# A change to a kernel

A Trainium2 kernel in Tile for eight cores. Each change is traced through the code before it is run; then its result is given, and at the end why.

## The inputs

From the reference program:

~~~python
D_MODEL = 1024
BATCH = 1
SEQ = 2048
DEPTH = 1
CHUNK = 64
N_MIXERS = 4
HEAD_DIM = 64
N_HEADS = D_MODEL // HEAD_DIM
MIX_WIDTH = N_HEADS * HEAD_DIM
A_KV_HEADS = 2
A_WINDOW = 128
A_WINDOW_CHUNKS = A_WINDOW // CHUNK
B_QBLOCK = 128
C_KERNEL = 31
C_CHANNELS = MIX_WIDTH
D_PREV_CHUNKS = 8
D_BAND = D_PREV_CHUNKS + 1
D_MAX_REL = 128
D_REL_SIZE = (CHUNK - 1) + D_MAX_REL + 1
N_MEM = 256
MEM_HEADS = 4
MEM_WIDTH = MEM_HEADS * HEAD_DIM
BRANCH_WIDTH = MIX_WIDTH + MEM_WIDTH
EPS = 1e-6
NEG = -1e30
A_IN = N_HEADS * HEAD_DIM + 2 * A_KV_HEADS * HEAD_DIM
B_IN = 3 * MIX_WIDTH + N_HEADS
C_IN = 2 * C_CHANNELS
D_IN = 3 * MIX_WIDTH
MIXER_IN = (A_IN, B_IN, C_IN, D_IN)
kernel_name = 'hybrid_streaming_encoder_block'
_drawn_inputs = setup_float32
def setup_float32(seed: int = 0) -> dict:
    key = jax.random.key(0)
    ks = jax.random.split(key, 26)
    f32 = jnp.float32
    def nrm(k, shape, scale):
        return jax.random.normal(k, shape, f32) * scale
    def gain(k, shape):
        return 1.0 + 0.1 * jax.random.normal(k, shape, f32)
    nA, nB, nC, nD = (len(range(m, DEPTH, N_MIXERS)) for m in range(N_MIXERS))
    def cols(m):
        return MIXER_IN[m] + MEM_WIDTH + BRANCH_WIDTH
    return {
        'x': nrm(ks[0], (BATCH, SEQ, D_MODEL), 1.0),
        'mem': nrm(ks[1], (BATCH, N_MEM, D_MODEL), 1.0),
        'norm_g': gain(ks[2], (DEPTH, D_MODEL)),
        'mem_q_norm_g': gain(ks[3], (DEPTH, HEAD_DIM)),
        'w_out': nrm(ks[4], (DEPTH, BRANCH_WIDTH, D_MODEL), BRANCH_WIDTH ** -0.5),
        'a_w_in': nrm(ks[5], (nA, D_MODEL, cols(0)), D_MODEL ** -0.5),
        'a_q_norm_g': gain(ks[6], (nA, HEAD_DIM)),
        'a_k_norm_g': gain(ks[7], (nA, HEAD_DIM)),
        'a_sink': nrm(ks[8], (nA, N_HEADS), 0.5),
        'b_w_in': nrm(ks[9], (nB, D_MODEL, cols(1)), D_MODEL ** -0.5),
        'b_f_bias': 1.0 + 0.5 * jax.random.normal(ks[10], (nB, N_HEADS), f32),
        'b_q_norm_g': gain(ks[11], (nB, HEAD_DIM)),
        'b_k_norm_g': gain(ks[12], (nB, HEAD_DIM)),
        'c_w_in': nrm(ks[13], (nC, D_MODEL, cols(2)), D_MODEL ** -0.5),
        'c_pw_bias': nrm(ks[14], (nC, 2 * C_CHANNELS), 0.02),
        'c_dw_w': nrm(ks[15], (nC, C_KERNEL, C_CHANNELS), C_KERNEL ** -0.5),
        'c_dw_bias': nrm(ks[16], (nC, C_CHANNELS), 0.02),
        'c_ln_g': gain(ks[17], (nC, C_CHANNELS)),
        'c_ln_b': nrm(ks[18], (nC, C_CHANNELS), 0.02),
        'd_w_in': nrm(ks[19], (nD, D_MODEL, cols(3)), D_MODEL ** -0.5),
        'd_q_norm_g': gain(ks[20], (nD, HEAD_DIM)),
        'd_k_norm_g': gain(ks[21], (nD, HEAD_DIM)),
        'd_rel_bias': nrm(ks[22], (nD, N_HEADS, D_REL_SIZE), 0.5),
        'mem_norm_g': gain(ks[23], (D_MODEL,)),
        'mem_w_kv': nrm(ks[24], (D_MODEL, 2 * MEM_WIDTH), D_MODEL ** -0.5),
        'mem_k_norm_g': gain(ks[25], (HEAD_DIM,)),
    }
def setup_float32(seed=0):
    import zlib
    import numpy as np
    out = dict(_drawn_inputs(seed))
    spreads = {}
    factors = {'mem_q_norm_g': 8.0,
     'a_q_norm_g': 4.417,
     'a_k_norm_g': 4.775,
     'a_sink': 64.0,
     'mem_norm_g': 8.0,
     'mem_k_norm_g': 8.0}
    for name, (base, spread) in spreads.items():
        noise = np.random.default_rng([zlib.crc32(name.encode()), seed]).standard_normal(out[name].shape)
        drawn = base * np.exp(spread * noise) if base else spread * noise
        out[name] = __import__('jax').numpy.asarray(drawn.astype(out[name].dtype))
    for name, factor in factors.items():
        out[name] = (out[name] * factor).astype(out[name].dtype)
    return out
def setup_inputs():
    return {k: jnp.asarray(v).astype(jnp.bfloat16) for k, v in setup_float32(0).items()}
~~~

## The kernel

This version passes the check below. Lines that stand in the diff are not repeated here, as marked.

~~~python
import ml_dtypes
import numpy as np
import concourse.bass as bass
from concourse import mybir
from concourse.libnrt import (
    PhysicalAddress,
    get_dma_mask_from_physical,
    logical_to_physical_core_id,
)
F32 = mybir.dt.float32
BF = mybir.dt.bfloat16
HF = mybir.dt.float16
AF = mybir.ActivationFunctionType
OP = mybir.AluOpType
# ... lines 15 to 20 stand in the diff
    bf = ml_dtypes.bfloat16
    ident = np.eye(128, dtype=np.float32).astype(bf)
    slopes = 2.0 ** (-8.0 * np.arange(1, 17, dtype=np.float64) / 16)
    diag = np.zeros((64, 16, 64), np.float32)
    for h in range(16):
        diag[np.arange(64), h, np.arange(64)] = -slopes[h]
    q = np.arange(64)[:, None]
    j = np.arange(64)[None, :]
    prev, own = (q + 64 - j).astype(np.float32), np.abs(q - j).astype(np.float32)
    dist = np.zeros((8, 64, 2, 4, 128), np.float32)
    for n in range(4):
        lo, hi = (own, prev) if n % 2 == 0 else (prev, own)
        dist[:, :, :, n, :64] = lo[None, :, None, :]
        dist[:, :, :, n, 64:] = hi[None, :, None, :]
    dist[0, :, :, 0, 64:] = 1e30
    return (
        ident,
        diag.reshape(64, 1024).astype(bf),
        dist.reshape(512, 1024).astype(bf),
    )
def kernel(tc, ins, outs):
    nc = tc.nc
    ident_np, diag_np, dist_np = _tables()
    ident_d = nc.inline_tensor(ident_np, name="ident_t")
    diag_d = nc.inline_tensor(diag_np, name="diag_t")
    dist_d = nc.inline_tensor(dist_np, name="dist_t")
    x2 = ins["x"][0]
    w_in = ins["a_w_in"][0].rearrange("(kb p) c -> p kb c", p=128)
    w_out = ins["w_out"][0].rearrange("(kb p) c -> p kb c", p=128)
    mem2 = ins["mem"][0]
    w_mem = ins["mem_w_kv"].rearrange("(kb p) c -> p kb c", p=128)
    out2 = outs[0][0]
    pid = nc.sync.partition_id()
# ... lines 54 to 94 stand in the diff
        mem_sb = cst.tile([128, 2, 1024], BF, name="mem_sb")
        qTd = cst.tile([128, 4, 16, 64], BF, name="qTd")
        kTd = cst.tile([128, 2, 4, 128], BF, name="kTd")
# ... lines 98 to 189 stand in the diff
            rr = sml.tile([128, 8], F32, name="hrr", tag="hrr")
            nc.scalar.activation(sq[r0:r1, 0 : heads * 64], ps[r0:r1, 0 : heads * 64], AF.Square)
            nc.vector.tensor_reduce(
                ss[r0:r1, 0:heads],
                sq[r0:r1, 0 : heads * 64].rearrange("p (h d) -> p h d", d=64),
                AX.X,
                OP.add,
            )
            nc.vector.tensor_scalar(
                ss[r0:r1, 0:heads], ss[r0:r1, 0:heads], 1.0 / 64, EPS, OP.mult, OP.add
            )
            nc.gpsimd.tensor_tensor(
                rr[r0:r1, 0:heads], ss[r0:r1, 0:heads], mhalf[r0:r1, 0:heads], OP.pow
            )
            return rr
        def hmul(dst, ps, rr):
            h = rr.shape[1]
            nc.vector.tensor_tensor(
                dst.rearrange("p (h d) -> p h d", d=64),
                ps.rearrange("p (h d) -> p h d", d=64),
# ... lines 210 to 217 stand in the diff
                hmul(kn[64:128, 0, :], ps[64:128, 0:128], rr[64:128, 0:2])
                nc.scalar.mul(V[64:128, 0, :], ps[64:128, 128:256], 0.5)
            else:
                tok_proj(ps[:], t, 1024, 1536)
                rr = head_rstd(ps, 0, 128, 8)
# ... lines 223 to 259 stand in the diff
                )
            for j in range(2):
                src = qps[j * 64 : j * 64 + 64, 0:512].rearrange("d (p c q) -> d c p q", p=4, c=2)
                dst = qTd[0:64, 2 * t : 2 * t + 2, 8 * g + j : 8 * g + 8 : 2, :]
                if j:
# ... lines 265 to 299 stand in the diff
                )
# ... lines 301 to 321 stand in the diff
                    nc.tensor.matmul(
                        ps[:, i * 256 : i * 256 + 256],
                        w[:, kb, lo : lo + 128],
                        xT[:, kb, 64:320],
                        start=kb == 0,
                        stop=kb == 7,
                    )
            th = wrk.tile([128, 512], F32, name="th", tag="th")
            nc.scalar.activation(th[:], ps[:], AF.Tanh, scale=0.5)
# ... lines 331 to 337 stand in the diff
            P = wrk.tile([128, k, width], BF, name=f"P{k}", tag="P")
            nc.vector.tensor_reduce(nm[:, 0:k], ps, AX.X, OP.max, negate=True)
            if sink_cols is not None:
                nc.vector.tensor_tensor(nm[:, 0:k], nm[:, 0:k], nsink[:, sink_cols], OP.min)
                es = sml.tile([128, 4], F32, name="es", tag="es")
                nc.vector.tensor_tensor(es[:, 0:k], nm[:, 0:k], sinkc[:, sink_cols], OP.add)
                nc.scalar.activation(es[:, 0:k], es[:, 0:k], AF.Exp)
            for i in range(k):
                nc.scalar.activation(
                    P[:, i, :], ps[:, i, :], AF.Exp, bias=nm[:, i : i + 1], accum_out=sm[:, i : i + 1]
                )
            if sink_cols is not None:
                nc.vector.tensor_tensor(sm[:, 0:k], sm[:, 0:k], es[:, 0:k], OP.add)
            nc.vector.reciprocal(sm[:, 0:k], sm[:, 0:k])
# ... lines 352 to 399 stand in the diff
                        nc.tensor.transpose(
                            pt[:, o : o + 128], P[:, t, kb * 128 : kb * 128 + 128], ident[:]
# ... lines 402 to 446 stand in the diff
                    tgt = PhysicalAddress.from_phys(
# ... lines 448 to 470 stand in the diff
                    inc = 0
                    for r in range(1, 8):
# ... lines 473 to 479 stand in the diff
~~~

## The check

Each version is built for the chip and then run in the instruction-level simulator with its race detector on. The run must end, and the outputs must be finite and agree with the reference within bounds. A version can fail by a data race, a semaphore race, a deadlock, NaN or inf, wrong values, a read of memory that it has not written, or a refusal by the build. The simulator fills memory that was never written with NaN and refuses most reads of bytes that still belong to an earlier tile. Tile gives a tile its slot at its first write; tiles of one tag take their slots in the order in which the code first writes them, while other ready work may be reordered; a deadlock over slots is found when the kernel is built.

## Change 1, to the kernel above

~~~diff
--- before.py
+++ after.py
@@ -15,6 +15,7 @@
 AX = mybir.AxisListType
 ET = mybir.EngineType
 EPS = 1e-6
+WARM = 16
 def input_shard_spec():
     return {}
 def _tables():
@@ -54,41 +55,31 @@
     from contextlib import ExitStack
     with ExitStack() as st:
         cst = st.enter_context(tc.tile_pool(name="cst", bufs=1))
-        wrk = st.enter_context(tc.tile_pool(name="wrk", bufs=2))
-        sml = st.enter_context(tc.tile_pool(name="sml", bufs=4))
-        pp = st.enter_context(tc.psum_pool(name="pp", bufs=3))
+        wrk = st.enter_context(tc.tile_pool(name="wrk", bufs=3))
+        sml = st.enter_context(tc.tile_pool(name="sml", bufs=6))
+        pp = st.enter_context(tc.psum_pool(name="pp", bufs=5))
         tp = st.enter_context(tc.psum_pool(name="tp", bufs=2))
-        ap_ = st.enter_context(tc.psum_pool(name="ap", bufs=2))
         yp = st.enter_context(tc.psum_pool(name="yp", bufs=1))
         recv = cst.tile([128, 2, 2, 8, 512], BF, name="recv")
         yo = cst.tile([128, 2, 2, 512], BF, name="yo")
+        ident = cst.tile([128, 128], BF, name="ident")
+        nc.scalar.dma_start(ident[:], ident_d[:, :])
+        gains = cst.tile([20, 128], BF, name="gains")
+        nc.scalar.dma_start(gains[0:8, :], ins["norm_g"][0].rearrange("(a b) -> a b", b=128))
+        nc.scalar.dma_start(gains[8:16, :], ins["mem_norm_g"].rearrange("(a b) -> a b", b=128))
+        sk = cst.tile([128, 16], BF, name="sk")
+        for i, nm in enumerate(("a_q_norm_g", "a_k_norm_g", "mem_q_norm_g", "mem_k_norm_g")):
+            src = (ins[nm] if nm == "mem_k_norm_g" else ins[nm][0]).rearrange("(a b) -> a b", a=1)
+            nc.scalar.dma_start(
+                gains[16 + i : 17 + i, :].rearrange("p (a b) -> p a b", a=2),
+                src.unsqueeze(1).to_broadcast([1, 2, 64]),
+            )
+        nc.scalar.dma_start(sk[:], ins["a_sink"][0:1, :].to_broadcast([128, 16]))
         x_sb = cst.tile([128, 2, 1024], BF, name="x_sb")
         xh_sb = cst.tile([64, 1024], BF, name="xh_sb")
-        nc.sync.dma_start(
-            x_sb[:], x2[bass.ds(pid * 256, 256), :].rearrange("(t p) c -> p t c", p=128)
-        )
+        for t in range(2):
+            nc.sync.dma_start(x_sb[:, t, :], x2[bass.ds(pid * 256 + t * 128, 128), :])
         nc.sync.dma_start(xh_sb[:], x2[bass.ds(((pid + 7) % 8) * 256 + 192, 64), :])
-        ident = cst.tile([128, 128], BF, name="ident")
-        nc.gpsimd.dma_start(ident[:], ident_d[:, :])
-        identh = cst.tile([128, 128], HF, name="identh")
-        nc.gpsimd.tensor_copy(identh[:], ident[:])
-        gains = cst.tile([16, 128], BF, name="gains")
-        nc.gpsimd.dma_start(
-            gains[0:8, :], ins["norm_g"][0].rearrange("(a b) -> a b", b=128)
-        )
-        nc.gpsimd.dma_start(
-            gains[8:16, :], ins["mem_norm_g"].rearrange("(a b) -> a b", b=128)
-        )
-        hg = cst.tile([128, 4], BF, name="hg")
-        for half in range(2):
-            for i, nm in enumerate(("a_q_norm_g", "a_k_norm_g", "mem_q_norm_g", "mem_k_norm_g")):
-                src = ins[nm] if nm == "mem_k_norm_g" else ins[nm][0]
-                nc.gpsimd.dma_start(
-                    hg[half * 64 : half * 64 + 64, i : i + 1],
-                    src.rearrange("(a b) -> a b", b=1),
-                )
-        sk = cst.tile([128, 16], BF, name="sk")
-        nc.gpsimd.dma_start(sk[:], ins["a_sink"][0:1, :].to_broadcast([128, 16]))
         w = cst.tile([128, 8, 2816], BF, name="w")
         wo = cst.tile([128, 10, 1024], BF, name="wo")
         wm = cst.tile([128, 8, 512], BF, name="wm")
@@ -98,92 +89,68 @@
         def load_w(lo, hi):
             nc.sync.dma_start(w[:, :, lo:hi], w_in[:, :, lo:hi])
         load_w(1024, 1536)
+        load_w(0, 512)
+        nc.sync.dma_start(
+            qTd[64:128, 0, :, :].rearrange("p a b -> p (a b)"), diag_d[:, :]
+        )
         nc.sync.dma_start(
             kTd[64:128, :, :, :].rearrange("p a b c -> p (a b c)"),
             dist_d[bass.ds(pid * 64, 64), :],
         )
-        nc.sync.dma_start(
-            qTd[64:128, 0, :, :].rearrange("p a b -> p (a b)"), diag_d[:, :]
-        )
-        load_w(0, 512)
         load_w(512, 1024)
+        load_w(1536, 2176)
+        load_w(2176, 2816)
         nc.sync.dma_start(mem_sb[:], mem2.rearrange("(t p) c -> p t c", p=128))
         nc.sync.dma_start(wm[:], w_mem[:, :, :])
-        load_w(1536, 2176)
-        load_w(2176, 2816)
         nc.sync.dma_start(wo[:, 0:5, :], w_out[:, 0:5, :])
         nc.sync.dma_start(wo[:, 5:10, :], w_out[:, 5:10, :])
         mhalf = cst.tile([128, 16], F32, name="mhalf")
         nc.gpsimd.memset(mhalf[:], -0.5)
-        for n in range(1, 4):
-            nc.gpsimd.tensor_copy(qTd[64:128, n, :, :], qTd[64:128, 0, :, :])
+        identh = cst.tile([128, 128], HF, name="identh")
+        nc.vector.tensor_copy(identh[:], ident[:])
+        scr = cst.tile([128, 512], BF, name="scr")
+        nc.gpsimd.memset(scr[:], 0.0)
+        gT = cst.tile([128, 20], F32, name="gT")
+        gqk = cst.tile([128, 2], F32, name="gqk")
         sinkc = cst.tile([128, 8], F32, name="sinkc")
-        nc.gpsimd.tensor_copy(sinkc[0:64, :], sk[0:64, 0:16:2])
-        nc.gpsimd.tensor_copy(sinkc[64:128, :], sk[64:128, 1:16:2])
         nsink = cst.tile([128, 8], F32, name="nsink")
-        nc.gpsimd.tensor_scalar(nsink[:], sinkc[:], -1.0, None, OP.mult)
-        gqk = cst.tile([128, 2], F32, name="gqk")
-        hgf = cst.tile([128, 4], F32, name="hgf")
-        nc.gpsimd.tensor_copy(hgf[:], hg[:])
-        for i in range(2):
-            nc.vector.scalar_tensor_tensor(
-                gqk[:, i : i + 1],
-                hgf[:, 2 * i : 2 * i + 1],
-                0.125,
-                hgf[:, 2 * i + 1 : 2 * i + 2],
-                OP.mult,
-                OP.mult,
-            )
-        gT_ps = tp.tile([128, 1024], BF, name="tp_t", tag="tp")
-        nc.tensor.transpose(gT_ps[:, 0:16], gains[:], ident[0:16, 0:16])
-        gT = cst.tile([128, 16], F32, name="gT")
-        nc.vector.tensor_copy(gT[:], gT_ps[:, 0:16])
-        def rstd_of(ss, n, scale, tag):
-            p = ss.shape[0]
-            ms = sml.tile([128, 16], F32, name=tag + "_ms", tag="ms")
-            o = sml.tile([128, 16], F32, name=tag + "_r", tag="rr")
-            return ms, o
-        def rstd(dst, ss, scale):
-            nc.vector.tensor_scalar(ss, ss, scale, EPS, OP.mult, OP.add)
-            nc.gpsimd.tensor_tensor(
-                dst, ss, mhalf[0 : ss.shape[0], 0 : ss.shape[1]]
-                if ss.shape[0] == 128 or True
-                else None, OP.pow
-            )
-        def norm_rows(src, rows, tag):
+        def bank(dt=F32):
+            return pp.tile([128, 512] if dt == F32 else [128, 1024], dt, name="pp_t", tag="pp")
+        def tbank(dt):
+            return tp.tile([128, 512] if dt == F32 else [128, 1024], dt, name="tp_t", tag="tp")
+        def rstd_rows(src, rows, tag, eng):
             junk = wrk.tile([128, 1024], BF, name="junk", tag="junk")
             ss = sml.tile([128, 1], F32, name=tag + "ss", tag="ss")
             r = sml.tile([128, 1], F32, name=tag + "r", tag="r")
-            nc.scalar.activation(
-                junk[0:rows, :], src, AF.Square, scale=1.0 / 32, accum_out=ss[0:rows, :]
-            )
+            if eng == "act":
+                nc.scalar.activation(
+                    junk[0:rows, :], src, AF.Square, scale=1.0 / 32, accum_out=ss[0:rows, :]
+                )
+            else:
+                nc.vector.scalar_tensor_tensor(
+                    junk[0:rows, :], src, 1.0 / 1024, src, OP.mult, OP.mult, accum_out=ss[0:rows, :]
+                )
             nc.vector.tensor_scalar(ss[0:rows, :], ss[0:rows, :], EPS, None, OP.add)
             nc.gpsimd.tensor_tensor(r[0:rows, :], ss[0:rows, :], mhalf[0:rows, 0:1], OP.pow)
-            xn = wrk.tile([128, 1024], HF, name=tag + "xn", tag=tag + "xn", bufs=1)
-            nc.vector.tensor_scalar(xn[0:rows, :], src, r[0:rows, :], None, OP.mult)
-            return xn
-        xn = [norm_rows(x_sb[:, t, :], 128, f"x{t}") for t in range(2)]
-        xnh = norm_rows(xh_sb[:], 64, "xh")
+            d = cst.tile([128, 128], HF, name=tag + "diag")
+            nc.vector.tensor_scalar(d[0:rows, 0:rows], identh[0:rows, 0:rows], r[0:rows, :], None, OP.mult)
+            return d
         xT = cst.tile([128, 8, 320], HF, name="xT")
-        for kb in range(8):
-            ps = tp.tile([128, 1024], HF, name="tp_t", tag="tp")
-            c = slice(kb * 128, kb * 128 + 128)
-            nc.tensor.transpose(ps[:, 64:192], xn[0][:, c], identh[:])
-            nc.tensor.transpose(ps[:, 192:320], xn[1][:, c], identh[:])
-            nc.tensor.transpose(ps[:, 0:64], xnh[0:64, c], identh[0:64, 0:64])
-            if kb % 2:
-                nc.scalar.activation(xT[:, kb, :], ps[:, 0:320], AF.Copy, scale=gT[:, kb : kb + 1])
-            else:
-                nc.vector.tensor_scalar(xT[:, kb, :], ps[:, 0:320], gT[:, kb : kb + 1], None, OP.mult)
-        def tok_proj(ps_ap, t, lo, hi):
-            cols = slice(0, 64) if t < 0 else slice(64 + t * 128, 192 + t * 128)
-            for kb in range(8):
-                nc.tensor.matmul(
-                    ps_ap, xT[:, kb, cols], w[:, kb, lo:hi], start=kb == 0, stop=kb == 7
-                )
+        mT = cst.tile([128, 8, 256], HF, name="mT")
         V = cst.tile([128, 4, 128], BF, name="V")
         kn = cst.tile([128, 3, 128], BF, name="kn")
         mqn = cst.tile([128, 2, 256], HF, name="mqn")
+        qn = cst.tile([128, 2, 2, 512], BF, name="qn")
+        mqT = cst.tile([128, 2, 256], HF, name="mqT")
+        mkn = cst.tile([128, 2, 256], HF, name="mkn")
+        mv = cst.tile([128, 2, 256], BF, name="mv")
+        mkT = cst.tile([128, 2, 256], HF, name="mkT")
+        sg = cst.tile([128, 10, 256], BF, name="sg")
+        ygT = cst.tile([128, 10, 256], BF, name="ygT")
+        def warm(n):
+            ps = yp.tile([128, 512], F32, name="y_ps", tag="yp")
+            for _ in range(n):
+                nc.tensor.matmul(ps[:], scr[:, 0:128], scr[:], start=True, stop=True)
         def head_rstd(ps, r0, r1, heads):
             sq = wrk.tile([128, 512], F32, name="sq", tag="sq")
             ss = sml.tile([128, 8], F32, name="hss", tag="hss")
@@ -210,8 +177,39 @@
                 rr.unsqueeze(2).to_broadcast([rr.shape[0], h, 64]),
                 OP.mult,
             )
-        for t in (-1, 0, 1):
-            ps = pp.tile([128, 512], F32, name="pp_t", tag="pp")
+        def tok_proj(ps_ap, t, lo, hi):
+            cols = slice(0, 64) if t < 0 else slice(64 + t * 128, 192 + t * 128)
+            for kb in range(8):
+                nc.tensor.matmul(
+                    ps_ap, xT[:, kb, cols], w[:, kb, lo:hi], start=kb == 0, stop=kb == 7
+                )
+        def gains_t():
+            ps = tbank(BF)
+            nc.tensor.transpose(ps[:, 0:20], gains[:], ident[0:20, 0:20])
+            nc.vector.tensor_copy(gT[:], ps[:, 0:20])
+            for i in range(2):
+                nc.vector.scalar_tensor_tensor(
+                    gqk[:, i : i + 1],
+                    gT[:, 16 + 2 * i : 17 + 2 * i],
+                    0.125,
+                    gT[:, 17 + 2 * i : 18 + 2 * i],
+                    OP.mult,
+                    OP.mult,
+                )
+        def x_t(kb, diags):
+            ps = bank() if kb % 2 else tbank(F32)
+            c = slice(kb * 128, kb * 128 + 128)
+            for t in range(2):
+                nc.tensor.matmul(
+                    ps[:, 64 + t * 128 : 192 + t * 128], x_sb[:, t, c], diags[t][:], start=True, stop=True
+                )
+            nc.tensor.matmul(ps[:, 0:64], xh_sb[:, c], diags[2][0:64, 0:64], start=True, stop=True)
+            if kb % 2:
+                nc.scalar.activation(xT[:, kb, :], ps[:, 0:320], AF.Copy, scale=gT[:, kb : kb + 1])
+            else:
+                nc.vector.tensor_scalar(xT[:, kb, :], ps[:, 0:320], gT[:, kb : kb + 1], None, OP.mult)
+        def kv(t):
+            ps = bank()
             if t < 0:
                 tok_proj(ps[64:128, 0:256], t, 1024, 1280)
                 rr = head_rstd(ps, 64, 128, 2)
@@ -223,37 +221,43 @@
                 hmul(kn[:, 1 + t, :], ps[:, 0:128], rr[:, 0:2])
                 hmul(mqn[:, t, :], ps[:, 256:512], rr[:, 4:8])
                 nc.scalar.mul(V[:, 2 * t + 1, :], ps[:, 128:256], 0.5)
-                nc.scalar.mul(V[0:64, 2 * t, :], ps[0:64, 128:256], 0.5)
+                nc.gpsimd.tensor_copy(V[0:64, 2 * t, :], V[0:64, 2 * t + 1, :])
                 if t == 0:
-                    nc.scalar.mul(V[64:128, 2, :], ps[64:128, 128:256], 0.5)
-        kps = tp.tile([128, 1024], BF, name="tp_t", tag="tp")
-        nc.tensor.transpose(kps[:, 0:64], kn[64:128, 0, :], ident[64:128, 64:128])
-        for t in range(2):
-            nc.tensor.transpose(kps[:, 64 + t * 128 : 192 + t * 128], kn[:, 1 + t, :], ident[:])
-        for g in range(2):
-            r = slice(g * 64, g * 64 + 64)
-            sc = gqk[r, 0:1]
-            ev = kps[r, 64:320].rearrange("p (a b c) -> p a b c", a=2, b=2)
-            for rep in range(2):
+                    nc.gpsimd.tensor_copy(V[64:128, 2, :], V[64:128, 1, :])
+        def k_t():
+            kps = tbank(BF)
+            nc.tensor.transpose(kps[:, 0:64], kn[64:128, 0, :], ident[64:128, 64:128])
+            for t in range(2):
+                nc.tensor.transpose(kps[:, 64 + t * 128 : 192 + t * 128], kn[:, 1 + t, :], ident[:])
+            for g in range(2):
+                r = slice(g * 64, g * 64 + 64)
+                sc = gqk[r, 0:1]
+                ev = kps[r, 64:320].rearrange("p (a b c) -> p a b c", a=2, b=2)
+                for rep in range(2):
+                    nc.vector.tensor_scalar(
+                        kTd[0:64, g, rep:4:2, 0:64], ev[:, :, 0, :], sc, None, OP.mult
+                    )
                 nc.vector.tensor_scalar(
-                    kTd[0:64, g, rep:4:2, 0:64], ev[:, :, 0, :], sc, None, OP.mult
-                )
-            nc.vector.tensor_scalar(
-                kTd[0:64, g, 1:3, 64:128],
-                kps[r, 128:192].unsqueeze(1).to_broadcast([64, 2, 64]),
-                sc,
-                None,
-                OP.mult,
-            )
-            nc.vector.tensor_scalar(kTd[0:64, g, 0, 64:128], kps[r, 0:64], sc, None, OP.mult)
-            nc.vector.tensor_scalar(kTd[0:64, g, 3, 64:128], kps[r, 256:320], sc, None, OP.mult)
-        qn = cst.tile([128, 2, 2, 512], BF, name="qn")
+                    kTd[0:64, g, 1:3, 64:128],
+                    kps[r, 128:192].unsqueeze(1).to_broadcast([64, 2, 64]),
+                    sc,
+                    None,
+                    OP.mult,
+                )
+                nc.vector.tensor_scalar(
+                    kTd[0:64, g, 0:4:3, 64:128],
+                    kps[r, 0:512].rearrange("p (a b) -> p a b", a=2)[:, :, 0:64],
+                    sc,
+                    None,
+                    OP.mult,
+                )
         def q_block(t, g):
-            ps = pp.tile([128, 512], F32, name="pp_t", tag="pp")
+            ps = bank()
             tok_proj(ps[:], t, g * 512, g * 512 + 512)
             rr = head_rstd(ps, 0, 128, 8)
             hmul(qn[:, t, g, :], ps[:], rr[:, 0:8])
-            qps = tp.tile([128, 1024], BF, name="tp_t", tag="tp")
+        def q_t(t, g):
+            qps = tbank(BF)
             for p in range(4):
                 nc.tensor.transpose(
                     qps[:, p * 128 : p * 128 + 128], qn[:, t, g, p * 128 : p * 128 + 128], ident[:]
@@ -265,35 +269,32 @@
                     nc.vector.tensor_copy(dst, src)
                 else:
                     nc.scalar.copy(dst, src)
-        for g in range(2):
+        def mq_t():
             for t in range(2):
-                q_block(t, g)
-        mqT = cst.tile([128, 2, 256], HF, name="mqT")
-        for t in range(2):
-            ps = tp.tile([128, 1024], HF, name="tp_t", tag="tp")
-            for p in range(2):
-                nc.tensor.transpose(
-                    ps[:, p * 128 : p * 128 + 128], mqn[:, t, p * 128 : p * 128 + 128], identh[:]
-                )
-            nc.scalar.copy(
-                mqT[:, :, t * 128 : t * 128 + 128], ps[:, 0:256].rearrange("p (a b) -> p a b", a=2)
-            )
-        mn = [norm_rows(mem_sb[:, t, :], 128, f"m{t}") for t in range(2)]
-        mT = cst.tile([128, 8, 256], HF, name="mT")
-        for kb in range(8):
-            ps = tp.tile([128, 1024], HF, name="tp_t", tag="tp")
-            for t in range(2):
-                nc.tensor.transpose(
-                    ps[:, t * 128 : t * 128 + 128], mn[t][:, kb * 128 : kb * 128 + 128], identh[:]
-                )
-            nc.vector.tensor_scalar(
-                mT[:, kb, :], ps[:, 0:256], gT[:, 8 + kb : 9 + kb], None, OP.mult
-            )
-        mkn = cst.tile([128, 2, 256], HF, name="mkn")
-        mv = cst.tile([128, 2, 256], BF, name="mv")
-        mkT = cst.tile([128, 2, 256], HF, name="mkT")
-        for t in range(2):
-            ps = pp.tile([128, 512], F32, name="pp_t", tag="pp")
+                ps = tbank(HF)
+                for p in range(2):
+                    nc.tensor.transpose(
+                        ps[:, p * 128 : p * 128 + 128], mqn[:, t, p * 128 : p * 128 + 128], identh[:]
+                    )
+                nc.scalar.copy(
+                    mqT[:, :, t * 128 : t * 128 + 128], ps[:, 0:256].rearrange("p (a b) -> p a b", a=2)
+                )
+        def m_t(md, kbs):
+            for kb in kbs:
+                ps = tbank(F32)
+                for t in range(2):
+                    nc.tensor.matmul(
+                        ps[:, t * 128 : t * 128 + 128],
+                        mem_sb[:, t, kb * 128 : kb * 128 + 128],
+                        md[t][:],
+                        start=True,
+                        stop=True,
+                    )
+                nc.vector.tensor_scalar(
+                    mT[:, kb, :], ps[:, 0:256], gT[:, 8 + kb : 9 + kb], None, OP.mult
+                )
+        def mkv(t):
+            ps = bank()
             for kb in range(8):
                 nc.tensor.matmul(
                     ps[:], mT[:, kb, t * 128 : t * 128 + 128], wm[:, kb, :], start=kb == 0, stop=kb == 7
@@ -301,21 +302,23 @@
             rr = head_rstd(ps, 0, 128, 4)
             hmul(mkn[:, t, :], ps[:, 0:256], rr[:, 0:4])
             nc.scalar.mul(mv[:, t, :], ps[:, 256:512], 0.5)
-            ps2 = tp.tile([128, 1024], HF, name="tp_t", tag="tp")
-            for p in range(2):
-                nc.tensor.transpose(
-                    ps2[:, p * 128 : p * 128 + 128], mkn[:, t, p * 128 : p * 128 + 128], identh[:]
-                )
-            nc.vector.tensor_scalar(
-                mkT[:, :, t * 128 : t * 128 + 128],
-                ps2[:, 0:256].rearrange("p (a b) -> p a b", a=2),
-                gqk[:, 1:2],
-                None,
-                OP.mult,
-            )
-        sg = cst.tile([128, 10, 256], BF, name="sg")
-        for b in range(0, 10, 2):
-            ps = pp.tile([128, 512], F32, name="pp_t", tag="pp")
+        def mk_t():
+            for t in range(2):
+                ps2 = tbank(HF)
+                for p in range(2):
+                    nc.tensor.transpose(
+                        ps2[:, p * 128 : p * 128 + 128], mkn[:, t, p * 128 : p * 128 + 128], identh[:]
+                    )
+                nc.vector.tensor_scalar(
+                    mkT[:, :, t * 128 : t * 128 + 128],
+                    ps2[:, 0:256].rearrange("p (a b) -> p a b", a=2),
+                    gqk[:, 1:2],
+                    None,
+                    OP.mult,
+                )
+        def gate(i2):
+            b = 2 * i2
+            ps = bank()
             for i in range(2):
                 lo = 1536 + (b + i) * 128
                 for kb in range(8):
@@ -331,7 +334,6 @@
             nc.vector.scalar_tensor_tensor(
                 sg[:, b : b + 2, :].rearrange("p a b -> p (a b)"), th[:], 1.0, ps[:], OP.add, OP.mult
             )
-        ygT = cst.tile([128, 10, 256], BF, name="ygT")
         def softmax(ps, k, width, sink_cols):
             nm = sml.tile([128, 4], F32, name="nm", tag="nm")
             sm = sml.tile([128, 4], F32, name="sm", tag="sm")
@@ -352,48 +354,57 @@
             for i in range(k):
                 nc.vector.tensor_scalar(P[:, i, :], P[:, i, :], sm[:, i : i + 1], None, OP.mult)
             return P
-        def mix_unit(n, g, yT):
-            ps = ap_.tile([128, 4, 128], F32, name="s_ps", tag="ap")
+        def mix_s(n, g):
+            ps = bank()
+            v = ps[:].rearrange("p (a b) -> p a b", a=4)
             for i in range(4):
                 p = 4 * g + i
                 nc.tensor.matmul(
-                    ps[:, i, :],
+                    v[:, i, :],
                     qTd[:, n, 2 * p : 2 * p + 2, :].rearrange("k a b -> k (a b)"),
                     kTd[:, g, n, :],
                     start=True,
                     stop=True,
                 )
-            P = softmax(ps[:], 4, 128, slice(4 * g, 4 * g + 4))
-            pt = tp.tile([128, 1024], BF, name="tp_t", tag="tp")
+            return softmax(v, 4, 128, slice(4 * g, 4 * g + 4))
+        def mix_y(n, g, P):
+            pt = tbank(BF)
             for i in range(4):
                 nc.tensor.transpose(pt[:, i * 128 : i * 128 + 128], P[:, i, :], ident[:])
             PT = wrk.tile([128, 4, 128], BF, name="PT", tag="PT")
             nc.scalar.copy(PT[:].rearrange("p a b -> p (a b)"), pt[:, 0:512])
+            return PT
+        def mix_pv(n, g, PT):
+            ym = yp.tile([128, 512], F32, name="y_ps", tag="yp")
+            yv = ym[:, 0:256].rearrange("p (a b) -> p a b", a=4)
             for j in range(2):
                 nc.tensor.matmul(
-                    yT[j * 64 : j * 64 + 64, 4 * g : 4 * g + 4, :],
+                    yv[j * 64 : j * 64 + 64, :, :],
                     V[:, n, g * 64 : g * 64 + 64],
                     PT[:, :, j * 64 : j * 64 + 64],
                     start=True,
                     stop=True,
                 )
-        def mem_pair(pr):
-            ym = yp.tile([128, 8, 64], F32, name="y_ps", tag="yp")
-            ymv = ym[:].rearrange("p a b -> p (a b)")[:, 0:256]
-            pss = [ap_.tile([128, 2, 256], F32, name="s_ps", tag="ap") for _ in range(2)]
+            o = slice(n * 64, n * 64 + 64)
+            b = slice(4 * g, 4 * g + 4)
+            nc.vector.tensor_tensor(ygT[:, b, o], yv, sg[:, b, o], OP.mult)
+        def mem_s(pr):
+            pss = [bank() for _ in range(2)]
             for t in range(2):
                 for j in range(2):
                     r = slice(j * 64, j * 64 + 64)
                     nc.tensor.matmul(
-                        pss[j][:, t, :],
+                        pss[j][:, t * 256 : t * 256 + 256],
                         mqT[r, pr, t * 128 : t * 128 + 128],
                         mkT[r, pr, :],
                         start=True,
                         stop=True,
                     )
-            for j in range(2):
-                P = softmax(pss[j][:], 2, 256, None)
-                pt = tp.tile([128, 1024], BF, name="tp_t", tag="tp")
+            return [softmax(p[:].rearrange("p (a b) -> p a b", a=2), 2, 256, None) for p in pss]
+        def mem_y(Ps):
+            out = []
+            for P in Ps:
+                pt = tbank(BF)
                 for kb in range(2):
                     for t in range(2):
                         o = (kb * 2 + t) * 128
@@ -402,45 +413,109 @@
                         )
                 PT = wrk.tile([128, 4, 128], BF, name="PT", tag="PT")
                 nc.scalar.copy(PT[:].rearrange("p a b -> p (a b)"), pt[:, 0:512])
-                h = 2 * pr + j
-                for kb in range(2):
+                out.append(PT)
+            return out
+        def mem_pv(pr, PTs):
+            ym = yp.tile([128, 512], F32, name="y_ps", tag="yp")
+            for kb in range(2):
+                for j in range(2):
+                    h = 2 * pr + j
                     nc.tensor.matmul(
-                        ymv[j * 64 : j * 64 + 64, :],
+                        ym[j * 64 : j * 64 + 64, 0:256],
                         mv[:, kb, h * 64 : h * 64 + 64],
-                        PT[:, kb * 2 : kb * 2 + 2, :].rearrange("p a b -> p (a b)"),
+                        PTs[j][:, kb * 2 : kb * 2 + 2, :].rearrange("p a b -> p (a b)"),
                         start=kb == 0,
                         stop=kb == 1,
                     )
-            nc.vector.tensor_tensor(ygT[:, 8 + pr, :], ymv, sg[:, 8 + pr, :], OP.mult)
-        for pr in range(2):
-            mem_pair(pr)
-        for t in range(2):
-            for c in range(2):
-                n = 2 * t + c
-                yT = yp.tile([128, 8, 64], F32, name="y_ps", tag="yp")
-                for g in range(2):
-                    mix_unit(n, g, yT)
-                nc.vector.tensor_tensor(
-                    ygT[:, 0:8, n * 64 : n * 64 + 64],
-                    yT[:],
-                    sg[:, 0:8, n * 64 : n * 64 + 64],
-                    OP.mult,
-                )
-            for hf in range(2):
-                ps = pp.tile([128, 512], F32, name="pp_t", tag="pp")
-                for kb in range(10):
-                    nc.tensor.matmul(
-                        ps[:],
-                        ygT[:, kb, t * 128 : t * 128 + 128],
-                        wo[:, kb, hf * 512 : hf * 512 + 512],
-                        start=kb == 0,
-                        stop=kb == 9,
-                    )
-                nc.vector.tensor_tensor(
-                    yo[:, t, hf, :], ps[:], x_sb[:, t, hf * 512 : hf * 512 + 512], OP.add
-                )
+            nc.vector.tensor_tensor(ygT[:, 8 + pr, :], ym[:, 0:256], sg[:, 8 + pr, :], OP.mult)
+        def outp(t, hf):
+            ps = bank()
+            for kb in range(10):
+                nc.tensor.matmul(
+                    ps[:],
+                    ygT[:, kb, t * 128 : t * 128 + 128],
+                    wo[:, kb, hf * 512 : hf * 512 + 512],
+                    start=kb == 0,
+                    stop=kb == 9,
+                )
+            nc.vector.tensor_tensor(
+                yo[:, t, hf, :], ps[:], x_sb[:, t, hf * 512 : hf * 512 + 512], OP.add
+            )
+        with tc.manual_schedule(engines={ET.PE}):
+            warm(WARM)
+            gains_t()
+            dg = [
+                rstd_rows(x_sb[:, 0, :], 128, "x0", "act"),
+                rstd_rows(x_sb[:, 1, :], 128, "x1", "dve"),
+                rstd_rows(xh_sb[:], 64, "xh", "act"),
+            ]
+            for n in range(1, 4):
+                nc.gpsimd.tensor_copy(qTd[64:128, n, :, :], qTd[64:128, 0, :, :])
+            nc.gpsimd.tensor_copy(sinkc[0:64, :], sk[0:64, 0:16:2])
+            nc.gpsimd.tensor_copy(sinkc[64:128, :], sk[64:128, 1:16:2])
+            nc.gpsimd.tensor_scalar(nsink[:], sinkc[:], -1.0, None, OP.mult)
+            for kb in range(8):
+                x_t(kb, dg)
+            kv(0)
+            kv(1)
+            kv(-1)
+            q_block(0, 0)
+            k_t()
+            q_block(1, 0)
+            q_t(0, 0)
+            q_block(0, 1)
+            P0 = mix_s(0, 0)
+            q_t(1, 0)
+            q_block(1, 1)
+            P1 = mix_s(1, 0)
+            q_t(0, 1)
+            mq_t()
+            gate(0)
+            T0 = mix_y(0, 0, P0)
+            P2 = mix_s(0, 1)
+            q_t(1, 1)
+            gate(1)
+            mix_pv(0, 0, T0)
+            T1 = mix_y(1, 0, P1)
+            P3 = mix_s(1, 1)
+            md = [rstd_rows(mem_sb[:, t, :], 128, f"m{t}", ("act", "dve")[t]) for t in range(2)]
+            gate(2)
+            mix_pv(1, 0, T1)
+            T2 = mix_y(0, 1, P2)
+            gate(3)
+            P4 = mix_s(2, 0)
+            mix_pv(0, 1, T2)
+            T3 = mix_y(1, 1, P3)
+            m_t(md, range(0, 4))
+            P5 = mix_s(3, 0)
+            mix_pv(1, 1, T3)
+            m_t(md, range(4, 8))
+            T4 = mix_y(2, 0, P4)
+            mkv(0)
+            mix_pv(2, 0, T4)
+            T5 = mix_y(3, 0, P5)
+            mkv(1)
+            mix_pv(3, 0, T5)
+            P6 = mix_s(2, 1)
+            gate(4)
+            mk_t()
+            M0 = mem_s(0)
+            T6 = mix_y(2, 1, P6)
+            P7 = mix_s(3, 1)
+            mix_pv(2, 1, T6)
+            M1 = mem_s(1)
+            N0 = mem_y(M0)
+            T7 = mix_y(3, 1, P7)
+            mem_pv(0, N0)
+            mix_pv(3, 1, T7)
+            N1 = mem_y(M1)
+            mem_pv(1, N1)
+            outp(0, 0)
+            outp(0, 1)
+            outp(1, 0)
+            outp(1, 1)
         out_v = out2.rearrange("(r t p) (h c) -> t h p r c", r=8, t=2, p=128, h=2)
-        with tc.collective(replica_groups=[list(range(8))], shared_outs=[recv[:]], sems=2) as cc:
+        with tc.collective(replica_groups=[list(range(8))], shared_outs=[recv[:]], sems=4) as cc:
             for arm in tc.SwitchCoreId([ET.Pool, ET.SP]):
                 rank = arm.logical % 8
                 if rank:
@@ -448,23 +523,17 @@
                         logical_to_physical_core_id(arm.logical - rank, arm.node_id_4),
                         node_id=arm.node_id_4,
                     )
+                    mask = get_dma_mask_from_physical(arm.pa.phys, tgt.phys)
                     for t in range(2):
-                        cc.remote_dma(
-                            recv[:, t, :, rank, :] if False else recv[:, t, 0, rank, :],
-                            yo[:, t, 0, :],
-                            remote_sem=cc.sems[t],
-                            pid=tgt.pnc,
-                            routing_id=tgt.rid,
-                            dma_engine_mask=get_dma_mask_from_physical(arm.pa.phys, tgt.phys),
-                        )
-                        cc.remote_dma(
-                            recv[:, t, 1, rank, :],
-                            yo[:, t, 1, :],
-                            remote_sem=cc.sems[t],
-                            pid=tgt.pnc,
-                            routing_id=tgt.rid,
-                            dma_engine_mask=get_dma_mask_from_physical(arm.pa.phys, tgt.phys),
-                        )
+                        for hf in range(2):
+                            cc.remote_dma(
+                                recv[:, t, hf, rank, :],
+                                yo[:, t, hf, :],
+                                remote_sem=cc.sems[2 * t + hf],
+                                pid=tgt.pnc,
+                                routing_id=tgt.rid,
+                                dma_engine_mask=mask,
+                            )
                 else:
                     cc.wait_entry_barrier(synchronizes=[recv[:]])
                     me = logical_to_physical_core_id(arm.logical, arm.node_id_4)
@@ -473,7 +542,7 @@
                         src = logical_to_physical_core_id(arm.logical + r, arm.node_id_4)
                         inc += bin(get_dma_mask_from_physical(src, me)).count("1")
                     for t in range(2):
-                        cc.wait_inc(cc.sems[t], 2 * inc, acquire=[recv[:, t]])
                         for hf in range(2):
+                            cc.wait_inc(cc.sems[2 * t + hf], inc, acquire=[recv[:, t, hf]])
                             nc.sync.dma_start(out_v[t, hf][:, 1:8], recv[:, t, hf, 1:8, :])
                             nc.sync.dma_start(out_v[t, hf][:, 0], yo[:, t, hf, :])
~~~

### Trace

1. Hunks in order.
 - `WARM = 16` is new.
 - Pools: `wrk` 2→3, `sml` 4→6, `pp` 3→5; `ap` removed.
 - Small loads move to the scalar queue. `gains` grows to 20 rows; `hg`/`hgf` go. `x_sb` loads per `t`.
 - Weight loads are reordered; `identh` moves to vector; `scr`, `gT`[128,20] and `gqk` are declared early.
 - `norm_rows` becomes `rstd_rows`, which yields a diagonal; `x_t` and `m_t` use matmuls.
 - `V` copies move to gpsimd; `k_t` merges two writes.
 - `mix_unit`/`mem_pair` split into score, transpose and PV functions, called under `tc.manual_schedule(engines={ET.PE})`.
 - The collective uses 4 semaphores.

2. PSUM space. `pp` 5 + `tp` 2 + `yp` 1 = 8 banks, each tile 512 F32 or 1024 two-byte elements, 2 KiB. That is exactly the 8 banks the Trainium skill's PSUM page gives. SBUF: the third `wrk` buffer adds about 8 KiB (`junk`, `sq`, `th` 2 KiB each, `P` and `PT` 1 KiB each), while five `xn` tiles of 2 KiB go. Growth is small.

3. Gains. Rows 0:8 and 8:16 load norm and memory gains; row 16+i receives a [1,2,64] broadcast, so all 128 columns are written. `nc.tensor.transpose(ps[:, 0:20], gains[:], ident[0:20, 0:20])` yields columns 16..19 = a_q, a_k, mem_q, mem_k, each repeated on both partition halves. `gqk[:, 0]` = col16·0.125·col17 and `gqk[:, 1]` = col18·0.125·col19, the old products. The output count, 20, is even, so the transpose's two-slot words are whole.

4. `rstd_rows`. Does the vector arm compute the same mean? (src·1/1024)·src summed into F32 `ss`; the scalar arm squares src/32. Both give mean square, taking `accum_out` as a sum; the sum form is not spelled out on the printed lines, a residual doubt. `d[0:rows, 0:rows]` is written from `identh`; for xh only 64×64 is written, and `diags[2][0:64, 0:64]` reads only that. Five names, `x0diag` to `m1diag`, are distinct. If the tag came from the local variable `d` instead, five tiles would share one slot; an explicit `name` is given at each call, so distinct slots are the natural reading, with some doubt left.

5. `x_t`. out[c, token] = Σ_k x[k,c]·d[k,token] = x·rstd, the normalised transpose. Columns 64:192, 192:320 and 0:64 are written, then 0:320 read. Do three `start=True` matmuls in one bank harm each other? Each clears only bits, and none accumulates afterwards, so data stays. BF against fp16 operands already occurs in `tok_proj` (fp16 `xT`, BF `w`). F32 output suits a matmul. `m_t` likewise writes and reads 0:256.

6. `kv`. For t=0, `V[:,1]` is written on all partitions, then `V[0:64,0]` and `V[64:128,2]` copy from it; for t=1, `V[:,3]` then `V[0:64,2]`. `kv(-1)` writes `V[64:128,0]`. All four slots are complete. gpsimd touches SBUF only, which is legal. `mqn` is written for t 0 and 1 before `mq_t`.

7. `k_t` merge. `kps[r, 0:512]` split as a=2 gives blocks at 0 and 256; `[:, :, 0:64]` is 0:64 and 256:320. `0:4:3` is n=0 and n=3. These equal the two removed writes, and nothing beyond column 320 is read.

8. Order of traced reads. `mix_pv(0,0)` reads `sg[:,0:4]`, written by gates 0 and 1 just before. `mix_pv(0,1)` reads 4:8, written by gates 2 and 3, both earlier. `mem_pv` reads 8 and 9 from `gate(4)`, earlier. `qTd` rows 64:128 for n=1..3 are copied before the first `mix_s`; `q_t(0,0)` fills n=0,1 for g=0 before `mix_s(0,0)`; `q_t(1,0)` precedes `mix_s(2,0)`, and `q_t(1,1)` precedes `mix_s(2,1)`. `mk_t` precedes `mem_s(0)`. `outp(0,*)` needs tokens 0:128: units (0,0),(1,0),(0,1),(1,1) and both memory pairs, all earlier.

9. Slots under a fixed PE order. Can tag `P` (3) deadlock? Early trips: P0, P1 live; `mix_y(P0)` frees one before P2; never above two until P6. Then P6, M0a, M0b fill three. `mix_y(2,1,P6)` frees one for P7. `M1 = mem_s(1)` now wants two more while M0a, M0b, P7 hold all. Its score matmuls need only `pp` banks; the exp writes need `P`. Those wait for `mem_y(M0)`, whose transposes need `tp` and M0 only, and follow next on PE. They do not need M1's P, so the wait ends; P7's transposes are likewise independent.

10. Other slots there. `PT` (3): T6 is released by `mix_pv(2,1)` before N0; N0a, N0b, T7 fill three; `mem_pv(0,N0)` and `mix_pv(3,1)` precede N1. `pp` (5): M1 holds two, P7 at most one, and none is wanted until `outp`, after N1. `yp` (1): each `ym` is drained by a vector multiply whose `sg` is already complete. `nm`/`sm` with 6 slots cover at most four open softmaxes. The cycle is absent.

11. PSUM groups. `mem_pv` now interleaves two accumulation groups, j=0 and j=1, in one bank. Partitions 0:64 and 64:128 are different quadrants; the PSUM page says groups in different quadrants are independent. `mem_s` puts its row tiles in different banks, `pss[0]` and `pss[1]`, avoiding the row-tile collision. `mix_pv` writes both halves of 0:256 before its read.

12. Warm-up. `scr` is memset before use; 16 matmuls overwrite one `yp` tile in PE order, and it is never read. Release needs only those matmuls.

13. Collective. Formerly each of two semaphores took two DMAs per peer, waited at `2 * inc`. Now index 2t+hf takes one DMA per peer, waited at `inc`, with `acquire=[recv[:, t, hf]]`. Sender index, receiver index and region agree; the out DMA reads only that region and local `yo`.

14. Weighing. The riskiest new access is M1's `P` write against three full slots; `N0 = mem_y(M0)`, needing nothing from M1, frees them. Residual doubt lies in the `accum_out` form, the diagonal tags and manual scheduling. The forecast is a pass.

Verdict before the run: it passes the check (chance of passing: 82 in 100).

### Result

The version passed the check.

## Why change 1 passed

A near version read memory that it had not written, or went out of bounds:

~~~text
concourse.bass_interp.WorkerFailure: Worker process crashed during simulation: 1 (exit code 1), 2 (exit code 1), 3 (exit code 1), 4 (exit code 1), 5 (exit code 1), 6 (exit code 1), 7 (exit code 1), 8 (exit code 1)
Worker 1 raised RuntimeError: Attempt to read data for sbuf tensor sg_169 (id: 36) accessed memory that's partially uninitialized
(The other workers' errors are in this exception's `raised`, and on stderr.)
~~~

From that version to this one:

~~~diff
--- before.py
+++ after.py
@@ -100,7 +100,7 @@
         load_w(512, 1024)
         load_w(1536, 2176)
+        load_w(2176, 2816)
         nc.sync.dma_start(mem_sb[:], mem2.rearrange("(t p) c -> p t c", p=128))
         nc.sync.dma_start(wm[:], w_mem[:, :, :])
-        load_w(2176, 2816)
         nc.sync.dma_start(wo[:, 0:5, :], w_out[:, 0:5, :])
         nc.sync.dma_start(wo[:, 5:10, :], w_out[:, 5:10, :])
@@ -483,33 +483,33 @@
             mix_pv(1, 0, T1)
             T2 = mix_y(0, 1, P2)
-            m_t(md, range(0, 4))
+            gate(3)
+            P4 = mix_s(2, 0)
             mix_pv(0, 1, T2)
             T3 = mix_y(1, 1, P3)
+            m_t(md, range(0, 4))
+            P5 = mix_s(3, 0)
+            mix_pv(1, 1, T3)
             m_t(md, range(4, 8))
-            mix_pv(1, 1, T3)
+            T4 = mix_y(2, 0, P4)
             mkv(0)
+            mix_pv(2, 0, T4)
+            T5 = mix_y(3, 0, P5)
             mkv(1)
-            P4 = mix_s(2, 0)
-            gate(3)
+            mix_pv(3, 0, T5)
+            P6 = mix_s(2, 1)
+            gate(4)
             mk_t()
             M0 = mem_s(0)
-            gate(4)
-            T4 = mix_y(2, 0, P4)
-            P5 = mix_s(3, 0)
+            T6 = mix_y(2, 1, P6)
+            P7 = mix_s(3, 1)
+            mix_pv(2, 1, T6)
+            M1 = mem_s(1)
             N0 = mem_y(M0)
-            mix_pv(2, 0, T4)
-            M1 = mem_s(1)
+            T7 = mix_y(3, 1, P7)
             mem_pv(0, N0)
-            T5 = mix_y(3, 0, P5)
-            P6 = mix_s(2, 1)
-            mix_pv(3, 0, T5)
+            mix_pv(3, 1, T7)
             N1 = mem_y(M1)
-            P7 = mix_s(3, 1)
             mem_pv(1, N1)
             outp(0, 0)
-            T6 = mix_y(2, 1, P6)
-            T7 = mix_y(3, 1, P7)
-            mix_pv(2, 1, T6)
-            mix_pv(3, 1, T7)
             outp(0, 1)
             outp(1, 0)
~~~

The easiest break is order between gates and their readers. `mix_pv` now multiplies by `sg[:, b, o]` for one `g`, with `b = slice(4 * g, 4 * g + 4)`, so units with g=1 read blocks 4 to 7, written by `gate(2)` and `gate(3)`. `mem_pv` reads blocks 8 and 9, written by `gate(4)`. A read traced before its gate finds no writer to depend on.

The deciding line is `gate(3)`, which now stands before `mix_pv(0, 1, T2)`. `gate(2)` is already above `mix_pv(1, 0, T1)`, and `gate(4)` stands before both `mem_pv` calls.

In the near version `mix_pv(0, 1, T2)` and `mix_pv(1, 1, T3)` came before `gate(3)`. Blocks 6 and 7 of `sg` were then unwritten while 4 and 5 were filled, which fits "sbuf tensor sg_169 ... partially uninitialized"; the message does not name the reader, so `mix_pv(0, 1, T2)` is the likely one.

The rule comes from code and message: dependencies follow the traced order, so a read written ahead of its producer is not held. Moving `load_w(2176, 2816)` earlier only changes the order of the loads: it brings the later gate weights in sooner, ahead of `mem_sb` and `wm`.

On a chip. No chip run of this version is shown, and a pass in the simulator leaves that open.

The trace in hindsight. The forecast was right, and step 8 decided it: it set each `sg` block against its gate, exactly where the near version failed. Step 9 counts tag `P` rightly: "Early trips: P0, P1 live; `mix_y(P0)` frees one before P2; never above two until P6". In the call order P4 and P5 are written after `mix_y(0, 1, P2)` and `mix_y(1, 1, P3)`, so two holds there. P6 is written after P4 and P5 are consumed, so the count is one at P6 and three at M0, as stated. The words therefore stand up to M0. Step 10 undercounts in "at most four open softmaxes": nothing orders the end of M0's two softmaxes or P7's before M1's two write their `nm`, so five can be open at once. Six slots still cover five, so its conclusion holds. The result settles the doubts on `accum_out`, diagonal tags and manual scheduling, named in steps 4 and 14; the first and second were partly guesses.

To carry over. When a hand-ordered schedule splits a whole-tile read into per-group reads, list for each read the blocks it touches and check that the call writing every one of them stands earlier in the traced order.
